# A change to a kernel

A Trainium2 kernel in raw Bass. Each change is traced through the code before it is run; then its result is given, and at the end why.

## The inputs

From the reference program:

~~~python
D_MODEL = 1024
BATCH = 1
SEQ = 1024
DEPTH = 1
DEC_BATCH = 8
DEC_SEQ = 4
PAST_LEN = 1024
PAGE_SIZE = 128
HEAD_DIM = 64
N_HEADS_A = D_MODEL // HEAD_DIM
D_ATTN = N_HEADS_A * HEAD_DIM
DILATED_BRANCHES = ((128, 1), (512, 4), (2048, 16))
MAX_WINDOW = max(w for w, _ in DILATED_BRANCHES)
BLK = 128
ATTN_SCALE = HEAD_DIM ** -0.5
N_BUCKETS = 32
MAX_EXACT = N_BUCKETS // 2
MAX_DISTANCE = MAX_WINDOW
SSM_HEAD_DIM = 64
N_HEADS_S = D_MODEL // SSM_HEAD_DIM
D_SSM = N_HEADS_S * SSM_HEAD_DIM
SSM_GROUPS = 2
D_STATE = 128
CONV_WIDTH = 4
CONV_DIM = D_SSM + 2 * SSM_GROUPS * D_STATE
SSD_CHUNK = 128
D_MIX = D_ATTN + D_SSM
D_IN_PROJ = 3 * D_ATTN + D_SSM + CONV_DIM + N_HEADS_S
D_FF = 4 * D_MODEL
EPS = 1e-6
kernel_name = 'hymba_dilated_ssd_decoder_step'
_drawn_inputs = setup_inputs
def setup_inputs(seed: int = 0) -> dict:
    key = jax.random.key(seed)
    ks = jax.random.split(key, 24)
    nrm = jax.random.normal
    win_buf = min(MAX_WINDOW, PAST_LEN)
    def gain(k, n):
        return 1.0 + 0.05 * nrm(k, (DEPTH, n), jnp.float32)
    dt0 = jnp.exp(jax.random.uniform(ks[12], (DEPTH, N_HEADS_S), jnp.float32, math.log(1e-3), math.log(1e-1)))
    return {
        'x_prompt': nrm(ks[0], (BATCH, SEQ, D_MODEL), jnp.float32),
        'x_sample': nrm(ks[1], (DEC_BATCH, DEC_SEQ, D_MODEL), jnp.float32),
        'cache_attn_k': nrm(ks[2], (DEPTH, DEC_BATCH, win_buf, N_HEADS_A, HEAD_DIM), jnp.float32),
        'cache_attn_v': nrm(ks[3], (DEPTH, DEC_BATCH, win_buf, N_HEADS_A, HEAD_DIM), jnp.float32),
        'state_conv': nrm(ks[4], (DEPTH, DEC_BATCH, CONV_WIDTH - 1, CONV_DIM), jnp.float32),
        'state_ssm': 0.1 * nrm(ks[5], (DEPTH, DEC_BATCH, N_HEADS_S, SSM_HEAD_DIM, D_STATE), jnp.float32),
        'norm_mix': gain(ks[6], D_MODEL),
        'w_in': nrm(ks[7], (DEPTH, D_MODEL, D_IN_PROJ), jnp.float32) * D_MODEL ** -0.5,
        'q_norm': gain(ks[8], HEAD_DIM),
        'k_norm': gain(ks[9], HEAD_DIM),
        'rel_bias': 0.5 * nrm(ks[10], (N_BUCKETS, N_HEADS_A), jnp.float32),
        'conv_w': nrm(ks[11], (DEPTH, CONV_WIDTH, CONV_DIM), jnp.float32) * CONV_WIDTH ** -0.5,
        'conv_b': 0.01 * nrm(ks[13], (DEPTH, CONV_DIM), jnp.float32),
        'dt_bias': dt0 + jnp.log(-jnp.expm1(-dt0)),
        'a_log': jnp.log(jax.random.uniform(ks[14], (DEPTH, N_HEADS_S), jnp.float32, 1.0, 16.0)),
        'd_skip': 1.0 + 0.1 * nrm(ks[15], (DEPTH, N_HEADS_S), jnp.float32),
        'ssm_norm': gain(ks[16], D_SSM),
        'w_out': nrm(ks[17], (DEPTH, D_MIX, D_MODEL), jnp.float32) * D_MIX ** -0.5,
        'norm_ffn': gain(ks[18], D_MODEL),
        'w_up': nrm(ks[19], (DEPTH, D_MODEL, D_FF), jnp.float32) * D_MODEL ** -0.5,
        'w_down': nrm(ks[20], (DEPTH, D_FF, D_MODEL), jnp.float32) * D_FF ** -0.5,
    }
def setup_inputs(seed=0):
    import zlib
    import numpy as np
    out = dict(_drawn_inputs(seed))
    spreads = {}
    factors = {'q_norm': 8.0, 'conv_b': 2.808}
    for name, (base, spread) in spreads.items():
        noise = np.random.default_rng([zlib.crc32(name.encode()), seed]).standard_normal(out[name].shape)
        drawn = base * np.exp(spread * noise) if base else spread * noise
        out[name] = jnp.asarray(drawn.astype(out[name].dtype))
    for name, factor in factors.items():
        out[name] = (out[name] * factor).astype(out[name].dtype)
    return out
~~~

## The kernel

This version passes the check below. Parts that the changes do not touch are left out, as marked.

~~~python
import math
from contextlib import ExitStack
from dataclasses import dataclass
import numpy as np
import concourse.bass as bass
from concourse import mybir
from concourse.alu_op_type import AluOpType as ALU
ACT = mybir.ActivationFunctionType
F32 = mybir.dt.float32
F32R = mybir.dt.float32r
AX = mybir.AxisListType.X
P = 128
D = 1024
KD = D // P
SEQ = 1024
NT = SEQ // P
NB_DEC, T_DEC = 8, 4
NS = NB_DEC * T_DEC
# ... lines 19 to 22 left out
NH = D // HD
NPAIR = NH // 2
XBC = 1536
# ... lines 26 to 29 left out
QK_TILES, XBC_TILES, Z_TILES = 2 * KD, XBC // P, KD
# ... lines 31 to 52 left out
C_IDENT, C_UPPER, C_LOWER, C_ONES, C_HEADONE = 0, P, 2 * P, 3 * P, 4 * P
# ... lines 54 to 93 left out
        self.primed, self.sems, self.stack = primed, [], ExitStack()
# ... lines 95 to 97 left out
        self.dram = dram
# ... lines 99 to 106 left out
    def sems(self, name, n=1):
        stack = self.part.stack if self.part else self.stack
        made = [stack.enter_context(self.nc.semaphore(f"{name}{i}")) for i in range(n)]
        if self.part:
            self.part.sems += made
            if self.part.primed:
                self.unprimed += made
        return made if n > 1 else made[0]
# ... lines 115 to 130 left out
    def c(self, start, width, rows=P):
        return self.const[0:rows, start:start + width]
# ... lines 133 to 139 left out
    dram = kit.dram
# ... lines 141 to 148 left out
class Ring:
    def __init__(self, kit, mem):
        def sb(n, d=F32):
            return mem.enter_context(kit.nc.sbuf_tensor(n, [P, 2, D], d))
        self.raw = sb("w_raw")
        self.hi, self.lo = (sb(n, F32R)[:].rearrange("p j (k m) -> p j k m", k=KD) for n in ("w_hi", "w_lo"))
        self.loaded = kit.sems("w_loaded", 2)
        self.hi_made, self.split = kit.sems("w_hi"), kit.sems("w_split")
        self.made = kit.sems("proj_made")
    def load(self, eng, dram, n):
        if n >= 2:
            eng.wait_ge(self.split, max(2 * (n - 1), 3))
        eng.dma_start(self.raw[:, n % 2, :], dram["w_feat"][n]).then_inc(self.loaded[n % 2], 16)
    def split_part(self, kit, pool, n, half, parts):
        j, ks = n % 2, slice(half * KD // parts, (half + 1) * KD // parts)
        raw = self.raw[:, j, :].rearrange("p (k m) -> p k m", k=KD)[:, ks, :]
        if half == 0:
            pool.wait_ge(self.loaded[j], 16 * (n // 2 + 1))
# ... lines 167 to 173 left out
    def cast_half(self, kit, pool, n, half):
        j, ks = n % 2, slice(half * KD // 2, (half + 1) * KD // 2)
        raw = self.raw[:, j, :].rearrange("p (k m) -> p k m", k=KD)[:, ks, :]
        if half == 0:
            pool.wait_ge(self.loaded[j], 16 * (n // 2 + 1))
# ... lines 179 to 188 left out
    def split_first(self, kit, pool, n, half):
        ks = slice(half * KD // 2, (half + 1) * KD // 2)
        raw = self.raw[:, n, :].rearrange("p (k m) -> p k m", k=KD)[:, ks, :]
        if half == 0:
            pool.wait_ge(self.loaded[n], 16)
# ... lines 194 to 204 left out
def project(kit, block, opened, small, ring, x_hi, x_lo, x_rinv, neg_a):
    nc, dram = kit.nc, kit.dram
# ... lines 207 to 210 left out
    with ExitStack() as mem:
        def sb(n, s, d=F32):
            return mem.enter_context(nc.sbuf_tensor(n, s, d))
# ... lines 214 to 241 left out
        x_hi_made, x_lo_made, x_squared, x_added = (kit.sems(f"x_{n}") for n in ("hi", "lo", "squared", "added"))
        x_summed, x_rooted, x_inverted, x_floored = (kit.sems(f"x_{n}") for n in ("summed", "rooted", "inverted", "floor"))
        dist_made, dist_copied, zeroed, q_scaled = (kit.sems(n) for n in ("dist_made", "dist_copied", "proj_zeroed",
                                                                          "q_scaled"))
        evicted, squared, sq_split, summed, floored, rooted, inverted, normed = (kit.sems(f"qk_{n}") for n in (
# ... lines 247 to 258 left out
        def _(sp):
# ... lines 260 to 264 left out
            sp.dma_start(bias[:], dram["dt_bias"].partition_broadcast(P)).then_inc(dt_loaded, 16)
            sp.dma_start(neg_a[:], dram["a_log"].partition_broadcast(P)).then_inc(dt_loaded, 16)
# ... lines 267 to 310 left out
        def _(pool):
            def split_v(o, part):
# ... lines 313 to 324 left out
            def split_sq(t):
                pool.wait_ge(squared, t + 1)
# ... lines 327 to 457 left out
        def _(act):
# ... lines 459 to 477 left out
            def square(t):
# ... lines 479 to 483 left out
                act.activation(sq[:], raw[:, t % 3, :], ACT.Square).then_inc(squared, 1)
# ... lines 485 to 562 left out
        def _(dve):
            dve.memset(rel_aug[NBUCKET:NBUCKET + 1, :], 1.0).then_inc(ones_set, 1)
            dve.memset(rtok[:], 1.0).then_inc(zeroed, 1)
            dve.memset(dt_raw[:, NT, :], 0.0).then_inc(zeroed, 1)
# ... lines 567 to 582 left out
            dve.wait_ge(zeroed, 2)
# ... lines 584 to 618 left out
            def keep_dt(n):
# ... lines 620 to 623 left out
                if t == 0:
                    dve.wait_ge(dt_loaded, 32)
                    dve.wait_ge(zeroed, 2)
# ... lines 627 to 655 left out
HALF = NT // 2
# ... lines 657 to 669 left out
def weave(kit, block, opened, v_copied, store_rest, opening, ring, x_hi, x_lo, x_rinv, neg_a):
    nc, dram = kit.nc, kit.dram
# ... lines 672 to 725 left out
    for d in range(ND):
        evict_at.setdefault(made_at[d], []).append(d)
        last = made_at[d]
        if d < NX:
            free = sorted(range(last + 1, last + 6), key=lambda n: (busy[n], n))[0:WIDTH]
            for t, n in enumerate(sorted(free)):
                tap_at.setdefault(n, []).append((d, t))
                busy[n] += 1.3
                last = n
# ... lines 735 to 740 left out
    with ExitStack() as mem:
        def sb(n, s, d=F32):
            return mem.enter_context(nc.sbuf_tensor(n, s, d))
# ... lines 744 to 870 left out
        def _(pe):
# ... lines 872 to 924 left out
            def values(m, h, g, b):
                last = b == HALF * (g + 1) - 1
# ... lines 927 to 965 left out
        def _(dve):
# ... lines 967 to 1042 left out
            def gate(d):
                if d == ND - 1:
                    for g, (c, w) in enumerate(GROUPS):
                        dve.wait_ge(tanhed, d + g + 1)
                        dve.scalar_tensor_tensor(out=half[:, c:c + w], in0=th[:, c:c + w], scalar=1.0,
                                                 in1=half[:, c:c + w], op0=ALU.add, op1=ALU.mult).then_inc(activated, 1)
                else:
                    w = CONV if d < NX else NTOK
                    dve.wait_ge(tanhed, d + 1)
                    dve.scalar_tensor_tensor(out=half[:, 0:w], in0=th[:, 0:w], scalar=1.0, in1=half[:, 0:w],
                                             op0=ALU.add, op1=ALU.mult).then_inc(activated, 1)
            def split_v(h):
# ... lines 1055 to 1084 left out
        def _(act):
# ... lines 1086 to 1103 left out
            def cast_k(h, part):
                cols = columns(part)
# ... lines 1106 to 1109 left out
                act.activation(k_two[:, cols], k_raw[:, cols], ACT.Copy).then_inc(qk_cast, 1)
            def cast_q(part, rows):
                cols = columns(part)
                act.activation(q_high[rows, cols], q_raw[0:HD, cols], ACT.Copy).then_inc(qk_cast, 1)
            def cast_q_low(part):
                cols = columns(part)
                act.activation(q_low[0:HD, cols], q_raw[HD:P, cols], ACT.Copy).then_inc(qk_cast, 1)
            def cast_v(h):
                act.wait_ge(v_loaded, 16 * (h // 2 + 1))
                if h >= 2:
                    act.wait_ge(multiplied, TICKS * (h - 1))
                act.activation(v_two[:, h % 2, :, 0:HD], v_raw[:, :, h % 2 * HD:(h % 2 + 1) * HD],
                               ACT.Copy).then_inc(v_cast, 1)
# ... lines 1123 to 1162 left out
            act.dma_start(dram["cum_rows"], cum_t).then_inc(opening.rows_stored, 16)
# ... lines 1164 to 1235 left out
        def sb(n, s):
            return mem.enter_context(kit.nc.sbuf_tensor(n, s, F32))
# ... lines 1238 to 1241 left out
HQ = NH // QUARTERS
WQ = HQ * HD
class Ahead:
    def __init__(self, kit, mem, sems):
        def sb(n, s):
            return mem.enter_context(kit.nc.sbuf_tensor(n, s, F32))
        self.w_raw, self.stage = sb("wo_raw", [P, 2, D]), sb("stage", [P, 3, NTOK])
        self.o_tok = sb("sa_otok", [P, WQ])
        self.xbc, self.zT, self.dt = sb("ss_xbc", [P, XBC_TILES, NS]), sb("ss_z", [P, KD, NS]), sb("ss_dt", [NS, NH])
        self.dt_quarters = sb("ss_dt4", [P, HQ])
        self.w_loaded, self.a_loaded, self.loaded = sems
# ... lines 1253 to 1257 left out
    def load(self, sp, dram):
# ... lines 1259 to 1262 left out
        sp.dma_start(self.xbc[:], dram["xbc"][:, SEQ:NTOK].rearrange("(f p) t -> p f t", p=P)).then_inc(self.loaded, 16)
        sp.dma_start(self.zT[:], dram["z"][:, SEQ:NTOK].rearrange("(f p) t -> p f t", p=P)).then_inc(self.loaded, 16)
        sp.dma_start(self.dt[:], dram["dt"][SEQ:NTOK, :]).then_inc(self.loaded, 16)
        for j in range(QUARTERS):
            sp.dma_start(self.dt_quarters[j * NS:(j + 1) * NS, :],
                         dram["dt"][SEQ:NTOK, j * HQ:(j + 1) * HQ]).then_inc(self.loaded, 16)
# ... lines 1269 to 1273 left out
def mixers(kit, block, opening, woven, ahead, skip, y_all, y_sums):
    nc, dram = kit.nc, kit.dram
    R = NH * T_DEC
    NC = NT
    KB = NPAIR // KP
    VS = 3
    with ExitStack() as mem:
        def sb(n, s, d=F32):
            return mem.enter_context(nc.sbuf_tensor(n, s, d))
# ... lines 1283 to 1285 left out
        zT, b_tok = sb("ssd_z", [P, KD, P]), sb("ssd_btok", [P, 2 * P])
        q_all, bias, bias_new = sb("sa_q", [P, NPAIR, NS]), sb("sa_bias", [R, NKEYS]), sb("sa_biasnew", [R, T_DEC])
        low, den, rden = sb("sa_min", [R, 1]), sb("sa_den", [R, 1]), sb("sa_rden", [P, 1])
        xdt, grown_1, xbc_odd = sb("ssd_xdt", [P, D]), sb("ssd_grown1", [P, NH // 2, P]), sb("ssd_xbc1", [P, XBC_TILES, P])
# ... lines 1290 to 1294 left out
        mixm, xbc, grown = (mixm_even, mixm_odd), (xbc_even, xbc_odd), (grown_0, grown_1)
        with nc.sbuf_tensor("sa_v", [P, VT, D], F32) as v:
            pass
# ... lines 1298 to 1303 stand in the diff
        misc_ps, in_odd_ps, t_ps = ps("ssd_misc", 512), ps("ssd_in1", 512), ps("sa_t", 512)
# ... lines 1305 to 1319 stand in the diff
            "common", "newloaded", "qloaded", "placed", "newbias"))
        (k_used, biased, exped, inverted, spread, p_flipped, p_kept, p_split, v_cast, v_split, v_used, owned,
         gathered, o_kept) = (
            kit.sems(f"sa_{n}") for n in (
                "kused", "biased", "exped", "inverted", "spread", "pflipped", "pkept", "psplit", "vcast",
# ... lines 1325 to 1331 stand in the diff
        mixed.scores, mixed.chunks, mixed.values = KB * NB_DEC, NC, VT * NB_DEC
        def heads(ap):
            return ap.rearrange("p (h c) -> p h c", c=HD)
        def per_head(ap, w=HD):
            return ap.unsqueeze(2).broadcast_to([P, ap.shape[1], w])
        def half(g):
            return slice(g * 512, (g + 1) * 512)
        def norm_ps(n):
            return off_ps if n + 1 < NC else misc_ps
        @block.sync
        def _(sp):
            def load_chunk(n):
                j, cols = n % 2, slice(n * P, (n + 1) * P)
# ... lines 1345 to 1365 stand in the diff
                        sp.wait_ge(k_used, KB * (b - 1) + u + 1)
                    sp.dma_start(kT[:, u, :, 0:FAR + DENSE],
# ... lines 1368 to 1383 left out
            sp.dma_start(bias[:, 0:NKEY], dram["bias_sample"]).then_inc(common, 16)
            sp.wait_ge(opening.rows_stored, 16)
# ... lines 1386 to 1399 stand in the diff
            load_z(0)
            sp.wait_ge(woven.tail_stored, 16)
# ... lines 1402 to 1415 stand in the diff
            sp.wait_ge(state_summed, 2 * NC)
# ... lines 1417 to 1419 left out
        def _(pe):
# ... lines 1421 to 1434 left out
            def sample_turn(b):
# ... lines 1436 to 1441 left out
                pe.transpose(t_ps[0:3 * NS, VT * R:NKT * R], probs[:, VT * P:NKEYS + 2 * NS],
                             kit.c(C_IDENT, R, R)).then_inc(p_flipped, 1)
            def sample_values(b, t):
# ... lines 1445 to 1448 left out
                pe.wait_ge(v_cast, u + 1 if u < VS else u + 2)
                pe.wait_ge(v_split, u + 1 if u < VS else u + 2)
# ... lines 1451 to 1476 left out
            def turn_x(n, g):
                if g == 0:
                    pe.wait_ge(loaded[n % 2], 16 * (n // 2 + 1))
                if 2 * n + g:
                    pe.wait_ge(x_kept, 2 * n + g)
                for f in range(4):
                    mm = pe.transpose(x_ps[:, f * P:(f + 1) * P], xbc[n % 2][:, 4 * g + f, :], kit.c(C_IDENT, P))
                mm.then_inc(x_turned, 1)
            def norm_sums(n):
                pe.wait_ge(sq_summed, 2 * (n + 1))
                if n + 1 < NC:
                    pe.wait_ge(state_summed, 2 * (n + 2))
                else:
                    pe.wait_ge(mix_made, 4 * NC)
# ... lines 1491 to 1494 left out
            def states(n, g):
                if 2 * n + g:
                    pe.wait_ge(state_summed, 2 * n + g)
# ... lines 1498 to 1503 left out
                          stop=True).then_inc(state_made, 1)
# ... lines 1505 to 1512 stand in the diff
                    if f % 2 == 0:
                        pe.wait_ge(mix_made, 4 * n + 2 * g + f // 2 + 1)
                    def out(r):
# ... lines 1516 to 1523 stand in the diff
                mm.then_inc(in_made, 1)
            def chunk_start(n):
                j = n % 2
                pe.wait_ge(loaded[j], 16 * (n // 2 + 1))
                if n >= 1:
                    pe.wait_ge(btok_kept, n)
                    pe.wait_ge(mix_made, 4 * n)
                for g in range(2):
                    pe.transpose(misc_ps[:, g * P:(g + 1) * P], xbc[j][:, KD + g, :], kit.c(C_IDENT, P))
                for g in range(2):
                    mm = pe.matmul(misc_ps[:, (2 + g) * P:(3 + g) * P], xbc[j][:, KD + g, :],
                                   xbc[j][:, KD + 2 + g, :], start=True, stop=True)
# ... lines 1536 to 1542 left out
            turn_x(0, 0)
            turn_x(0, 1)
            chunk_start(0)
            sample_turn(0)
            for n in range(NC):
                if n:
# ... lines 1549 to 1555 left out
                    inner(n, 1)
                    if n + 1 < NC:
# ... lines 1558 to 1563 stand in the diff
                    states(n, 1)
                    inner(n, 1)
                sample_values(n, 0)
                if n == 0:
# ... lines 1568 to 1584 stand in the diff
        @block.gpsimd
        def _(pool):
            def place(b):
                if b:
                    pool.wait_ge(k_used, KB * b)
                for h in range(2):
# ... lines 1591 to 1593 left out
                    cols = bass.AP(rows.tensor, rows.offset + h * T_DEC,
                                   [list(rows.ap[0]), [R + 2 * T_DEC, NPAIR], [1, T_DEC]])
                    pool.tensor_copy(cols, q_all[h * HD:(h + 1) * HD, :, b * T_DEC:(b + 1) * T_DEC]).then_inc(placed, 1)
# ... lines 1597 to 1604 left out
            def weigh_x(n):
# ... lines 1606 to 1608 left out
                pool.tensor_tensor(heads(xw[:]), heads(xdt[:]), per_head(decays[:, 1, n, :]), ALU.mult).then_inc(xw_made, 1)
            def sum_squares(n):
                by_group = sq[:].rearrange("p (g f) t -> p g f t", g=2)
                pool.wait_ge(squared, n + 1)
# ... lines 1613 to 1615 left out
            def grow(n, g):
                pool.wait_ge(grown_exp, 2 * n + g - 1)
                pool.wait_ge(loaded[n % 2], 16 * (n // 2 + 1))
                pool.tensor_tensor(grown[g][:], grown[g][:],
                                   xbc[n % 2][:, KD + 2 + g, :].unsqueeze(1).broadcast_to([P, NH // 2, P]),
                                   ALU.mult).then_inc(grown_made, 1)
            def decay(n, g):
                pool.wait_ge(in_made, 2 * n + g + 1)
                pool.wait_ge(state_summed, 2 * n + g - 1)
# ... lines 1625 to 1627 left out
            pool.memset(q_diag[:], 0.0).then_inc(zeroed, 1)
            pool.wait_ge(q_loaded, 16 * (KB + 1))
            pool.wait_ge(zeroed, 1)
            place(0)
            pool.wait_ge(common, 16)
            pool.tensor_copy(bias_new[:], bias[:, FAR + DENSE:NKEY]).then_inc(zeroed, 1)
            pool.wait_ge(zeroed, 2)
            pool.memset(bias[:, FAR + DENSE + T_DEC:NKEYS], -NEG).then_inc(zeroed, 1)
            pool.wait_ge(zeroed, 3)
            new_bias(0)
            pool.wait_ge(woven.multiplied, TICKS * NH)
# ... lines 1639 to 1650 stand in the diff
                    new_bias(n)
                if n + 1 < NC:
# ... lines 1653 to 1656 left out
                if n + 1 < NC:
                    grow(n + 1, 0)
# ... lines 1659 to 1673 stand in the diff
                act.wait_ge(seg_low, 4 * (4 * n + q + 1))
# ... lines 1675 to 1681 stand in the diff
            def segment_next(n, q):
                act.wait_ge(grown_exp, 2 * n + q // 2 - 1)
                segment(n, q)
# ... lines 1685 to 1699 left out
            def cast_v(b, t):
                u = VT * b + t
                act.wait_ge(v_loaded[t], 16 * (b + 1))
                if u >= VS:
                    act.wait_ge(v_used, u - VS + 1)
                act.activation(v_hi[:, u % VS, :], v[:, t, :], ACT.Copy).then_inc(v_cast, 1)
            def exponent(b):
                act.wait_ge(biased, 2 * b + 2)
                act.activation(probs[:, NKEYS:].rearrange("p (s k) -> p s k", s=2),
                               probs[:, NKEYS - NS:NKEYS].unsqueeze(1).broadcast_to([R, 2, NS]), ACT.Exp, bias=low[:],
                               scale=-1.0).then_inc(exped, 1)
                act.wait_ge(exped, 2 * b + 1)
# ... lines 1712 to 1721 stand in the diff
            woven.act_tail()
            segment(0, 2)
# ... lines 1724 to 1726 left out
            act.wait_ge(woven.o_kept, 2 * NH)
            for j in range(2):
# ... lines 1729 to 1744 stand in the diff
                    keep_probs(n)
                spread_den(n)
                if n + 1 < NC:
                    keep_b(n + 1)
                    cast_v(n, 3)
                    cast_v(n, 4)
                    grow_exp(n + 1, 1)
                    segment_next(n + 1, 2)
                    segment_next(n + 1, 3)
            mixed.act_tail = square, cast_v
        @block.vector
        def _(dve):
            def mix(n, q):
                m = mixm[n % 2][:, 4 * q:4 * q + 4, :]
                dve.wait_ge(seg_exp, 4 * n + q + 1)
                dve.wait_ge(cb_masked, n + 1)
                dve.tensor_tensor(m, m, cb[:, q // 2, :].unsqueeze(1).broadcast_to([P, 4, P]),
                                  ALU.mult).then_inc(mix_made, 1)
            def mask_cb(n):
# ... lines 1764 to 1781 stand in the diff
                    dve.wait_ge(xw_made, n)
                    dve.wait_ge(in_made, 2 * n)
                dve.tensor_tensor(heads(xdt[:, half(g)]), heads(x_ps[:]), per_head(dt[:, n, 8 * g:8 * g + 8]),
                                  ALU.mult).then_inc(x_kept, 1)
            def add_state(n, g):
                dve.wait_ge(state_made, 2 * n + g + 1)
                if n == 0:
# ... lines 1789 to 1792 left out
                    dve.tensor_copy(state[:, half(g)], off_ps[:]).then_inc(state_summed, 1)
                    return
                dve.wait_ge(state_decayed, 2 * n + g - 1)
                dve.tensor_tensor(state[:, half(g)], state[:, half(g)], off_ps[:], ALU.add).then_inc(state_summed, 1)
            def keep_norm(n):
# ... lines 1798 to 1820 left out
            def split_v(b, t):
                u = VT * b + t
                dve.wait_ge(v_cast, u + 1 if u < VS else u + 2)
                dve.tensor_tensor(v_lo[:, t, :], v[:, t, :], v_hi[:, u % VS, :].bitcast(F32),
                                  ALU.subtract).then_inc(v_split, 1)
            def split_new():
                dve.wait_ge(v_cast, VS + 1)
                dve.tensor_tensor(new_stack[NS:2 * NS, :], own[NS:2 * NS, :], new_stack[NS:2 * NS, :].bitcast(F32),
                                  ALU.subtract).then_inc(v_split, 1)
            def keep_own(b):
# ... lines 1831 to 1836 left out
            def keep_out(b):
# ... lines 1838 to 1844 left out
            weigh(0, 0)
            weigh(0, 1)
# ... lines 1847 to 1851 left out
            mix(0, 3)
            for n in range(NC):
# ... lines 1854 to 1867 stand in the diff
                    add_state(n, 1)
                else:
                    add_state(0, 0)
                    invert(0)
# ... lines 1872 to 1893 stand in the diff
    sums, sq = y_sums[:, 0, :], y_sums[:, 1, :]
    QS = KD * KD
# ... lines 1896 to 1901 left out
    with ExitStack() as mem:
        def sb(n, s, d=F32):
            return mem.enter_context(nc.sbuf_tensor(n, s, d))
        w_raw, stage, xbc, zT, dt = ahead.w_raw, ahead.stage, ahead.xbc, ahead.zT, ahead.dt
        with ExitStack() as early:
            def sb(n, s, d=F32):
                return early.enter_context(nc.sbuf_tensor(n, s, d))
            state = sb("ss_state", [P, 3, D])
            x_tok, xdt, xw = sb("ss_x", [P, WQ]), sb("ss_xdt", [P, WQ]), sb("ss_xw", [P, WQ])
        def sb(n, s, d=F32):
            return mem.enter_context(nc.sbuf_tensor(n, s, d))
# ... lines 1913 to 1919 left out
        kit.m_at = nc.sbuf_base
# ... lines 1921 to 1923 left out
        with ExitStack() as early:
            def sb(n, s, d=F32):
                return early.enter_context(nc.sbuf_tensor(n, s, d))
            sq_s, b_tok, cb = sb("ys_sq", [P, KD, NS]), sb("ss_btok", [P, P]), sb("ss_cb", [P, NS])
            b_own, mixm = sb("ss_bown", [P, 2, P]), sb("ss_m", [P, HQ, NS])
# ... lines 1929 to 1939 left out
        w_loaded, a_loaded, loaded = ahead.w_loaded, ahead.a_loaded, ahead.loaded
# ... lines 1941 to 1947 left out
        squared, summed = kit.sems("h_squared"), kit.sems("h_summed")
# ... lines 1949 to 2049 left out
        def _(pool):
            pool.wait_ge(mixed.k_used, mixed.scores)
# ... lines 2052 to 2091 left out
        def _(sp):
# ... lines 2093 to 2107 left out
                sp.dma_start(state[:, b % 3, :], dram["state_in"][b]).then_inc(state_loaded[b % 3], 16)
            for k in range(3, KD):
# ... lines 2110 to 2116 stand in the diff
            load_x(0)
            load_x(1)
# ... lines 2119 to 2215 left out
        def _(pe):
# ... lines 2217 to 2231 left out
            def carried(b):
                pe.wait_ge(owned, b + 1)
                pe.wait_ge(state_loaded[b % 3], 16 * (b // 3 + 1))
                if b == 0:
                    pe.wait_ge(seg_exp, 1)
# ... lines 2237 to 2240 left out
            def grown(b, second):
# ... lines 2242 to 2250 left out
                    mm = pe.matmul(in_ps[:, j * WQ:(j + 1) * WQ], b_own[quarter(j), b % 2, :], xw[quarter(j), :],
                                   start=True, stop=True)
# ... lines 2253 to 2259 stand in the diff
                step(k, (0, 1))
                if k == 1:
                    sample_gather(last)
                if k == 3:
                    turn_out()
                if k == 5:
                    norm_sums(last)
            pe.wait_ge(mixed.o_kept, NB_DEC)
            pe.wait_ge(mixed.norm_kept, mixed.chunks)
            pe.wait_ge(loaded, 112)
            for half in range(2):
                for j in range(QUARTERS):
                    mm = pe.matmul(in_ps[quarter(j), half * P:(half + 1) * P], xbc[:, 2 * j + half, :], kit.c(C_IDENT, P),
# ... lines 2273 to 2275 left out
            for j in range(QUARTERS):
                pe.matmul(misc_ps[quarter(j), 0:P], xbc[:, KD + j // 2, :], kit.c(C_IDENT, P), start=True, stop=True)
            for j in range(QUARTERS):
                mm = pe.matmul(misc_ps[quarter(j), P:P + NS], xbc[:, KD + j // 2, :], xbc[:, KD + 2 + j // 2, :],
# ... lines 2280 to 2294 left out
            for q in range(QS):
# ... lines 2296 to 2299 left out
                if q == KD:
                    pe.wait_ge(mix_made, 1)
# ... lines 2302 to 2307 left out
                    mm.then_inc(in_made, 1)
# ... lines 2309 to 2454 left out
        def _(act):
# ... lines 2456 to 2458 left out
            square, cast_v = mixed.act_tail
            act.wait_ge(mixed.k_used, mixed.scores)
            act.wait_ge(mixed.in_made, 2 * mixed.chunks - 1)
            act.wait_ge(mixed.mix_made, 4 * mixed.chunks)
            cast_a(0)
            act.wait_ge(mixed.state_made, 2 * mixed.chunks)
# ... lines 2465 to 2468 left out
            act.wait_ge(mixed.in_made, 2 * mixed.chunks)
            act.wait_ge(mixed.v_used, mixed.values)
# ... lines 2471 to 2474 left out
            act.wait_ge(mixed.gathered, NB_DEC + 1)
# ... lines 2476 to 2484 left out
            act.activation(mixm[:].rearrange("p h t -> p (h t)"), off_ps[:, 0:HQ * NS], ACT.Exp).then_inc(seg_exp, 1)
# ... lines 2486 to 2509 left out
            def square(o):
# ... lines 2511 to 2517 left out
                act.activation(square_at(o), h[:, o, :], ACT.Square).then_inc(squared, 1)
# ... lines 2519 to 2660 left out
        def _(dve):
# ... lines 2662 to 2678 left out
            def own_rows(b):
# ... lines 2680 to 2683 left out
                dve.tensor_tensor(c_own[:, b % 2], xbc[:, KD + 2:KD + 4, :],
                                  kit.c(C_BMASK + b * NS, NS).unsqueeze(1).broadcast_to([P, 2, NS]), ALU.mult)
                dve.tensor_tensor(b_own[:, b % 2, :], b_tok[:], kit.c(C_BROW + b, 1).broadcast_to([P, P]),
# ... lines 2687 to 2700 left out
            def scale(k):
                dve.wait_ge(y_rooted, 2 + 4 * (k // (KD // 2) + 1))
# ... lines 2703 to 2709 stand in the diff
            split_v(last, 3)
            keep_norm(last - 1)
# ... lines 2712 to 2718 stand in the diff
                split_a(k)
            keep_norm(last)
# ... lines 2721 to 2725 left out
            dve.wait_ge(loaded, 112)
            dve.tensor_tensor(dta[:], dt[:], neg_a[0:NS, :], ALU.mult).then_inc(dta_made, 1)
            dve.wait_ge(dta_made, 1)
            dve.tensor_tensor(steps[:], kit.c(C_UPPER_S, NS, NS).unsqueeze(1).broadcast_to([NS, NH, NS]),
                              per_head(dta[:], NS, NS), ALU.mult).then_inc(steps_made, 1)
            dve.tensor_tensor(dta_own[:], dta[:].unsqueeze(1).broadcast_to([NS, NB_DEC, NH]),
                              per_head(kit.c(C_BROW, NB_DEC, NS), NS, NH, NB_DEC), ALU.mult).then_inc(steps_made, 1)
            dve.wait_ge(kept, 2)
            dve.tensor_tensor(quarter_heads(xdt[:]), quarter_heads(x_tok[:]), per_head(ahead.dt_quarters[:], P, HD, HQ),
# ... lines 2735 to 2738 left out
            dve.wait_ge(seg_exp, 1)
            dve.tensor_tensor(mixm[:], mixm[:], cb[:].unsqueeze(1).broadcast_to([P, HQ, NS]), ALU.mult).then_inc(mix_made, 1)
# ... lines 2741 to 2744 left out
            for q in range(KD - 1, QS):
                if q % KD == KD - 1 and q < QS - 1:
                    evict(q // KD)
                if q == KD:
                    dve.wait_ge(in_made, 1)
# ... lines 2750 to 2763 left out
                if q == max(STATE_AT):
                    dve.wait_ge(off_made, NB_DEC)
                    dve.wait_ge(in_made, 1)
# ... lines 2767 to 2770 left out
                    dve.tensor_tensor(y[:], y[:], xdt[:], ALU.add).then_inc(finish, 2)
                if q == TURN_AT:
# ... lines 2773 to 2778 left out
                    dve.tensor_tensor(yT, yT, zT[:], ALU.mult).then_inc(finish, 1)
# ... lines 2780 to 2801 left out
            def add_square(o):
                dve.wait_ge(squared, o + 1)
# ... lines 2804 to 2817 left out
            def scale_x(k):
                dve.wait_ge(stat_rooted, 2)
                dve.wait_ge(squared, k + 1)
# ... lines 2821 to 3107 left out
PAR_MIX, PAR_Q, PAR_K, PAR_FFN, PAR_SSM, PAR_SKIP = (KD * n for n in range(6))
PAR_END = 6 * KD
def build(nc, dram):
    with ExitStack() as stack:
        kit = Kit(nc, stack, dram)
        small = stack.enter_context(nc.sbuf_tensor("params", [P, PAR_END], F32))
        neg_a = stack.enter_context(nc.sbuf_tensor("neg_a", [P, NH], F32))
        skip = small[:, PAR_SKIP:PAR_SKIP + KD]
        kit.scan_at = nc.sbuf_base
# ... lines 3117 to 3132 left out
        y_sums = stack.enter_context(nc.sbuf_tensor("y_sums", [P, 2, NTOK], F32))
        kit.low_at = nc.sbuf_base
        ahead = Ahead(kit, stack, ahead_sems)
        second = kit.open_part()
        mixed = mixers(kit, block, start_of_scan, woven, ahead, skip, h, y_sums)
# ... lines 3138 to 3147 left out
def lay_out(a):
    f = {k: np.asarray(v) for k, v in a.items()}
    w_in = f["w_in"][0]
    q, k, v, z, xbc, dt = np.split(w_in, [D, 2 * D, 3 * D, 4 * D, 4 * D + XBC], axis=1)
# ... lines 3152 to 3191 left out
    arrays, dram = {}, {}
    for name, a in lay_out(inputs).items():
        arrays[f"in_{name}"] = a
        dram[name] = nc.dram_tensor(f"in_{name}", a.shape, F32, kind="ExternalInput").ap()
    for name, shape in _OUTS.items():
        dram[name] = nc.dram_tensor(f"out_{name}", shape, F32, kind="ExternalOutput").ap()
    for name, shape in _SCRATCH.items():
        dram[name] = nc.dram_tensor(f"tmp_{name}", shape, F32).ap()
# ... lines 3200 to 3217 left out
~~~

## The check

Each version is built for the chip and then run in the instruction-level simulator with its race detector on. The run must end, and the outputs must be finite and agree with the reference within bounds. A version can fail by a data race, a semaphore race, a deadlock, NaN or inf, wrong values, a read of memory that it has not written, or a refusal by the build. The simulator fills memory that was never written with NaN and refuses most reads of bytes that still belong to an earlier tile.

## Change 1, to the kernel above

~~~diff
--- before.py
+++ after.py
@@ -1298,6 +1298,7 @@
         v_lo, v_hi = sb("sa_vlo", [P, VT, D], F32R), sb("sa_vhi", [P, VS, D], F32R)
         state, new_stack = sb("ssd_state", [P, D]), sb("sa_vnew", [P, D], F32R)
         sq, own = sb("ssd_sq", [P, KD, P]), sb("sa_own", [P, D])
+        skip_diag = sb("ssd_skipdiag", [P, KD, P])
         o_tok = ahead.o_tok
         x_ps, in_ps, off_ps = (ps(f"ssd_{n}", 512) for n in ("xturn", "in", "off"))
         s_ps = ps("sa_s", 1024)
@@ -1305,15 +1306,15 @@
         y_ps = in_ps, in_odd_ps
         cb = misc_ps[:, 2 * P:4 * P].rearrange("p (g t) -> p g t", g=2)
         mixed = Mixed()
-        loaded, rows_loaded = kit.sems("ssd_loaded", 2), kit.sems("ssd_rows", 2)
+        loaded, rows_loaded = kit.sems("ssd_loaded", 2), kit.sems("ssd_rows", 4)
         z_loaded = kit.sems("ssd_zloaded")
         (zeroed, x_turned, bcb_made, x_kept, xdt_made, xw_made, btok_kept, cb_masked,
-         seg_low, seg_exp, mix_made, in_made, grown_exp, grown_made, y_skipped,
+         seg_low, seg_exp, mix_made, in_made, grown_exp, grown_made,
          state_made, state_decayed, state_summed, gated, squared, sq_summed, normed, norm_kept, stored) = (
              kit.sems(f"ssd_{n}") for n in (
                  "zeroed", "xturned", "bcb", "xkept", "xdtdone", "xwdone", "btokkept",
                  "cbmasked", "seglow", "segexp", "mixdone", "indone", "grownexp", "growndone",
-                 "yskipped", "stdone", "stdecayed", "stsummed", "gated", "squared",
+                 "stdone", "stdecayed", "stsummed", "gated", "squared",
                  "sqsummed", "normsum", "normkept", "stored"))
         k_loaded, v_loaded = kit.sems("sa_kloaded", KB), kit.sems("sa_vloaded", VT)
         common, new_loaded, q_loaded, placed, new_biased = (kit.sems(f"sa_{n}") for n in (
@@ -1325,7 +1326,7 @@
                 "vsplit", "vused", "owned", "gathered", "okept"))
         mixed.state_made = state_made
         mixed.k_used, mixed.in_made, mixed.mix_made = k_used, in_made, mix_made
-        mixed.state_summed, mixed.y_skipped, mixed.gated = state_summed, y_skipped, gated
+        mixed.state_summed, mixed.gated = state_summed, gated
         mixed.normed, mixed.norm_kept, mixed.v_used, mixed.owned, mixed.o_kept = normed, norm_kept, v_used, owned, o_kept
         mixed.stored, mixed.v_split, mixed.gathered = stored, v_split, gathered
         mixed.t_ps = t_ps
@@ -1345,21 +1346,22 @@
                 if n >= 2:
                     sp.wait_ge(x_turned, 2 * (n - 1))
                     sp.wait_ge(bcb_made, n - 1)
-                    sp.wait_ge(y_skipped, 2 * (n - 1))
+                    sp.wait_ge(gated, 2 * (n - 1))
                 if n >= 3:
                     sp.wait_ge(grown_made, 2 * (n - 2))
                 sp.dma_start(xbc[j][:], dram["xbc"][:, cols].rearrange("(f p) t -> p f t", p=P)).then_inc(loaded[j], 16)
             def load_z(n):
                 if n:
-                    sp.wait_ge(gated, n)
+                    sp.wait_ge(gated, 2 * n)
                 sp.dma_start(zT[:], dram["z"][:, n * P:(n + 1) * P].rearrange("(f p) t -> p f t", p=P)
                              ).then_inc(z_loaded, 16)
-            def load_rows(n):
+            def load_rows(n, g):
+                hs = slice(8 * g, 8 * g + 8)
                 if n >= 2:
-                    sp.wait_ge(in_made, 2 * (n - 1))
-                sp.dma_start(mixm[n % 2][:].rearrange("p h t -> p (h t)"),
-                             dram["cum_rows"][n * NH:(n + 1) * NH, :].rearrange("h t -> (h t)").partition_broadcast(P)
-                             ).then_inc(rows_loaded[n % 2], 16)
+                    sp.wait_ge(in_made, 2 * (n - 2) + g + 1)
+                sp.dma_start(mixm[n % 2][:, hs, :].rearrange("p h t -> p (h t)"),
+                             dram["cum_rows"][n * NH + 8 * g:n * NH + 8 * g + 8, :].rearrange("h t -> (h t)").partition_broadcast(P)
+                             ).then_inc(rows_loaded[2 * (n % 2) + g], 16)
             def load_k(b):
                 for u in range(KB):
                     if b >= 1:
@@ -1386,14 +1388,16 @@
             sp.wait_ge(woven.biased, NT * NH)
             sp.wait_ge(woven.flipped, TICKS * NH)
             sp.wait_ge(woven.feat_stored, woven.xbc_stores)
-            load_rows(0)
+            load_rows(0, 0)
+            load_rows(0, 1)
             load_chunk(0)
             sp.wait_ge(woven.multiplied, TICKS * NH)
             load_v(0)
             woven.store_last(sp)
             for i in range(3):
                 sp.dma_start(own[i * NS:(i + 1) * NS, :], dram["v"][SEQ:NTOK, :]).then_inc(new_loaded, 16)
-            load_rows(1)
+            load_rows(1, 0)
+            load_rows(1, 1)
             sp.wait_ge(woven.ring.made, woven.dense)
             load_chunk(1)
             sp.wait_ge(woven.feat_stored, woven.stores)
@@ -1402,14 +1406,15 @@
             for j in range(2):
                 sp.wait_ge(woven.mix_stored[j], 16 * NPAIR)
             for n in range(NC):
+                if n + 2 < NC:
+                    load_rows(n + 2, 0)
                 if n + 1 < NC:
                     load_k(n + 1)
-                if n:
-                    load_z(n)
                 if n + 2 < NC:
                     load_chunk(n + 2)
-                    load_rows(n + 2)
+                    load_rows(n + 2, 1)
                 if n + 1 < NC:
+                    load_z(n + 1)
                     load_v(n + 1)
                 if n == NC - 2:
                     ahead.load(sp, dram)
@@ -1505,8 +1510,10 @@
             def inner(n, g):
                 if g == 0:
                     pe.wait_ge(x_kept, 2 * n + 2)
+                if n == 0:
+                    pe.wait_ge(zeroed, 6)
                 if n:
-                    pe.wait_ge(y_skipped, 2 * n + g - 1)
+                    pe.wait_ge(gated, 2 * n + g - 1)
                     pe.wait_ge(grown_made, 2 * n + g - 1)
                     pe.wait_ge(state_summed, 2 * n + g - 1)
                 for f in range(4):
@@ -1516,8 +1523,10 @@
                         return y_ps[g][r * HD:(r + 1) * HD, f * P:(f + 1) * P]
                     def cols(r):
                         return slice((8 * g + 2 * f + r) * HD, (8 * g + 2 * f + r + 1) * HD)
+                    pe.matmul(y_ps[g][:, f * P:(f + 1) * P], skip_diag[:, 4 * g + f, :], xbc[n % 2][:, 4 * g + f, :],
+                              start=True, stop=False)
                     for r in range(2):
-                        mm = pe.matmul(out(r), xdt[:, cols(r)], mixm[n % 2][:, 8 * g + 2 * f + r, :], start=True, stop=(n == 0))
+                        mm = pe.matmul(out(r), xdt[:, cols(r)], mixm[n % 2][:, 8 * g + 2 * f + r, :], start=False, stop=(n == 0))
                     if n:
                         for r in range(2):
                             mm = pe.matmul(out(r), state[:, cols(r)], grown[g][:, 2 * f + r, :], start=False, stop=True)
@@ -1558,6 +1567,8 @@
                         chunk_start(n + 1)
                     sample_turn(n)
                     states(n, 1)
+                    if n + 1 < NC:
+                        turn_x(n + 1, 0)
                 else:
                     states(n, 0)
                     inner(n, 0)
@@ -1568,17 +1579,17 @@
                     chunk_start(n + 1)
                 sample_values(n, 1)
                 if n + 1 < NC:
-                    turn_x(n + 1, 0)
+                    turn_x(n + 1, 1 if n else 0)
                 sample_values(n, 2)
                 if n == 0:
-                    pe.wait_ge(zeroed, 5)
+                    pe.wait_ge(zeroed, 6)
                     pe.wait_ge(v_cast, VS + 1)
                     pe.wait_ge(v_split, VS + 1)
                 sample_new_values(n)
-                if n + 1 < NC:
-                    turn_x(n + 1, 1)
                 if n:
                     norm_sums(n - 1)
+                else:
+                    turn_x(1, 1)
                 sample_values(n, 3)
                 sample_values(n, 4)
             mixed.pe_tail = sample_gather, turn_out, norm_sums
@@ -1639,12 +1650,14 @@
             pool.wait_ge(woven.ring.made, woven.dense)
             pool.memset(p_new[3 * NS:P, :].bitcast(F32), 0.0).then_inc(zeroed, 1)
             pool.wait_ge(zeroed, 4)
+            pool.tensor_tensor(skip_diag[:], kit.c(C_IDENT, P).unsqueeze(1).broadcast_to([P, KD, P]),
+                               skip[:].unsqueeze(2).broadcast_to([P, KD, P]), ALU.mult).then_inc(zeroed, 1)
             weigh_x(0)
             pool.wait_ge(woven.tail_stored, 16)
             pool.wait_ge(woven.feat_stored, woven.stores)
             pool.wait_ge(xw_made, 1)
             pool.memset(new_stack[3 * NS:P, :].bitcast(F32), 0.0).then_inc(zeroed, 1)
-            pool.wait_ge(zeroed, 5)
+            pool.wait_ge(zeroed, 6)
             for n in range(NC):
                 if n:
                     decay(n, 0)
@@ -1659,15 +1672,16 @@
                     weigh_x(n + 1)
                     grow(n + 1, 1)
                 if n == 1:
-                    pool.wait_ge(rows_loaded[0], 32)
+                    for g in range(2):
+                        pool.wait_ge(rows_loaded[g], 32)
                     kit.clear(pool)
             mixed.sum_squares = sum_squares
         @block.scalar
         def _(act):
             def segment(n, q):
                 m = mixm[n % 2]
-                if q == 0:
-                    act.wait_ge(rows_loaded[n % 2], 16 * (n // 2 + 1))
+                if q % 2 == 0:
+                    act.wait_ge(rows_loaded[2 * (n % 2) + q // 2], 16 * (n // 2 + 1))
                 for h in range(4 * q, 4 * q + 4):
                     act.activation(m[:, h, :], m[:, h, :], ACT.Relu, bias=cum[:, n, h:h + 1],
                                    scale=-1.0).then_inc(seg_low, 1)
@@ -1675,7 +1689,7 @@
                 act.activation(m[:, 4 * q:4 * q + 4, :], m[:, 4 * q:4 * q + 4, :], ACT.Exp,
                                scale=-1.0).then_inc(seg_exp, 1)
             def grow_exp(n, g):
-                act.wait_ge(rows_loaded[n % 2], 16 * (n // 2 + 1))
+                act.wait_ge(rows_loaded[2 * (n % 2) + g], 16 * (n // 2 + 1))
                 if n >= 2:
                     act.wait_ge(in_made, 2 * n + g - 1)
                 act.activation(grown[g][:], mixm[n % 2][:, 8 * g:8 * g + 8, :], ACT.Exp).then_inc(grown_exp, 1)
@@ -1712,10 +1726,9 @@
                 act.activation(probs[:, 0:NKEYS], probs[:, 0:NKEYS], ACT.Exp, bias=low[:], scale=-1.0,
                                accum_out=den[:]).then_inc(exped, 1)
             def square(n):
-                act.wait_ge(gated, n + 1)
+                act.wait_ge(gated, 2 * n + 2)
                 if n:
                     act.wait_ge(normed, n)
-                act.wait_ge(y_skipped, 2 * n + 2)
                 act.activation(sq[:], y_all[:, :, n * P:(n + 1) * P], ACT.Square).then_inc(squared, 1)
             segment(0, 0)
             segment(0, 1)
@@ -1729,16 +1742,24 @@
                 act.wait_ge(woven.mix_stored[j], 16 * NPAIR)
             keep_probs(0)
             for n in range(NC):
-                for t in range(VS):
-                    cast_v(n, t)
-                if n == 0:
+                cast_v(n, 0)
+                if n:
+                    if n + 1 < NC:
+                        grow_exp(n + 1, 0)
+                        segment_next(n + 1, 0)
+                    cast_v(n, 1)
+                    cast_v(n, 2)
+                    if n + 1 < NC:
+                        segment_next(n + 1, 1)
+                else:
+                    cast_v(0, 1)
+                    cast_v(0, 2)
                     act.wait_ge(new_loaded, 48)
                     act.wait_ge(woven.feat_stored, woven.stores)
                     act.activation(new_stack[0:3 * NS, :], own[0:3 * NS, :], ACT.Copy).then_inc(v_cast, 1)
-                if n + 1 < NC:
-                    grow_exp(n + 1, 0)
-                    segment_next(n + 1, 0)
-                    segment_next(n + 1, 1)
+                    grow_exp(1, 0)
+                    segment_next(1, 0)
+                    segment_next(1, 1)
                 if n:
                     exponent(n)
                     square(n - 1)
@@ -1764,18 +1785,11 @@
                 dve.wait_ge(btok_kept, n + 1)
                 dve.tensor_tensor(cb, cb, kit.c(C_UPPER, P).unsqueeze(1).broadcast_to([P, 2, P]),
                                   ALU.mult).then_inc(cb_masked, 1)
-            def add_skip(n, g):
+            def gate(n, g):
                 dve.wait_ge(in_made, 2 * n + g + 1)
-                for f in range(4 * g, 4 * g + 4):
-                    op = dve.scalar_tensor_tensor(out=y_all[:, f, n * P:(n + 1) * P], in0=xbc[n % 2][:, f, :],
-                                                  scalar=skip[:, f:f + 1], in1=y_ps[g][:, f % 4 * P:(f % 4 + 1) * P],
-                                                  op0=ALU.mult, op1=ALU.add)
-                op.then_inc(y_skipped, 1)
-            def gate(n):
-                dve.wait_ge(y_skipped, 2 * n + 2)
-                yt = y_all[:, :, n * P:(n + 1) * P]
                 dve.wait_ge(z_loaded, 16 * (n + 1))
-                dve.tensor_tensor(yt, yt, zT[:], ALU.mult).then_inc(gated, 1)
+                dve.tensor_tensor(y_all[:, 4 * g:4 * g + 4, n * P:(n + 1) * P], y_ps[g][:].rearrange("p (f t) -> p f t", f=4),
+                                  zT[:, 4 * g:4 * g + 4, :], ALU.mult).then_inc(gated, 1)
             def weigh(n, g):
                 dve.wait_ge(x_turned, 2 * n + g + 1)
                 if n and g == 0:
@@ -1854,14 +1868,13 @@
                 if n:
                     mix(n, 2)
                     mix(n, 3)
-                    add_skip(n, 0)
+                    gate(n, 0)
                     split_v(n, 0)
                     split_v(n, 1)
-                    gate(n - 1)
                     softmax_min(n)
                     keep_out(n - 1)
                     add_state(n, 0)
-                    add_skip(n, 1)
+                    gate(n, 1)
                     invert(n)
                     split_v(n, 2)
                     split_probs(n)
@@ -1872,22 +1885,25 @@
                     split_v(0, 0)
                     add_state(0, 1)
                     split_v(0, 1)
-                    add_skip(0, 0)
+                    gate(0, 0)
                     split_v(0, 2)
-                    add_skip(0, 1)
+                    gate(0, 1)
                     split_new()
                 if n + 1 < NC:
                     mask_cb(n + 1)
+                    if n:
+                        weigh(n + 1, 0)
                     split_v(n, 3)
-                    weigh(n + 1, 0)
+                    weigh(n + 1, 1 if n else 0)
                     split_v(n, 4)
-                    weigh(n + 1, 1)
+                    if n == 0:
+                        weigh(1, 1)
                     mix(n + 1, 0)
                     mix(n + 1, 1)
                     if n:
                         keep_norm(n - 1)
                     keep_own(n)
-            mixed.dve_tail = keep_own, gate, keep_out, keep_norm, split_v
+            mixed.dve_tail = keep_own, keep_out, keep_norm, split_v
     return mixed
 def outward(kit, block, mixed, ahead, spent, neg_a, skip, gain, gain_ffn, h, y_sums):
     nc, dram = kit.nc, kit.dram
@@ -2110,7 +2126,7 @@
                 sp.wait_ge(a_lo_made, k - 2)
                 ahead.load_a(sp, dram, k)
                 if k == KD - 1:
-                    sp.wait_ge(mixed.gated, mixed.chunks)
+                    sp.wait_ge(mixed.gated, 2 * mixed.chunks)
                     sp.wait_ge(mixed.in_made, 2 * mixed.chunks)
                     for b in range(3):
                         load_state(b)
@@ -2253,7 +2269,7 @@
                 mm.then_inc(state_made, 1)
             sample_gather, turn_out, norm_sums = mixed.pe_tail
             last = mixed.chunks - 1
-            pe.wait_ge(mixed.y_skipped, 2 * mixed.chunks)
+            pe.wait_ge(mixed.gated, 2 * mixed.chunks)
             pe.wait_ge(mixed.state_summed, 2 * mixed.chunks)
             for k in range(KD):
                 pe.wait_ge(a_lo_made, k + 1)
@@ -2703,7 +2719,7 @@
                 dve.scalar_tensor_tensor(out=h[:, k, 0:SEQ], in0=h[:, k, 0:SEQ], scalar=gain[:, k:k + 1],
                                          in1=y_sums[:, k // (KD // 2), 0:SEQ], op0=ALU.mult,
                                          op1=ALU.mult).then_inc(y_scaled, 1)
-            keep_own, gate, keep_out, keep_norm, split_v = mixed.dve_tail
+            keep_own, keep_out, keep_norm, split_v = mixed.dve_tail
             last = mixed.chunks - 1
             split_a(0)
             split_a(1)
@@ -2712,7 +2728,6 @@
             split_v(last, 4)
             keep_own(last)
             split_a(2)
-            gate(last)
             keep_out(last)
             split_a(3)
             for k in range(4, KD):
~~~

### Trace

1. The hunks in order.
 - Allocation: `skip_diag`, [P, 8, 128] F32, 4 KiB per partition, after `own`.
 - Semaphores: `ssd_rows` grows from 2 to 4 and `y_skipped` disappears, a net gain of one.
 - SP: `load_chunk` waits on `gated`, `load_z` on `2 * n`, `load_rows` moves half a chunk, and the loop order changes.
 - PE: `inner` gains a diagonal matmul and takes `start=False` on the xdt ones; `turn_x` and `norm_sums` move; `zeroed` waits become 6.
 - Pool: builds `skip_diag`, a sixth `zeroed` increment; waits on two row semaphores before `kit.clear`.
 - ACT: per-half row waits, casts interleaved with segments.
 - DVE: `add_skip` is gone, `gate` works per group from PSUM, `weigh` moves.
 - `outward`: `gated` to 16, `gate` out of the tail.

2. Is the new product right? `skip_diag[k, f, m]` is ident[k, m] times skip[k, f]. Since a matmul gives lhsT.T @ rhs, the output is skip[m, f] * x[m, t], exactly the old scaled term. `gate` then multiplies the sum by z: (y + skip x) z, as before. The Pool product reads and writes only SBUF, with broadcast shapes [P, 8, 128] on both sides.

3. Does accumulation in `y_ps[g]` survive? The diagonal matmul writes 128 partitions by 128 columns with `start=True`. The Trainium skill's PSUM page says this clears bits across the whole 2 KiB bank on the quadrants written, then sets those written. The xdt matmuls at partitions 0-63 and 64-127 have `start=False`, so they find set bits and add; for n ≥ 1 the state matmuls add again. The next f clears the bits of earlier slices, but slice f has received all five writes by then. Data remain intact. Each group is closed before the next opens.

4. Is `skip_diag` ready at the first `inner`? Pool increments of `zeroed` are q_diag 1, bias_new 2, bias 3, p_new 4, skip_diag 5, new_stack 6. `pe.wait_ge(zeroed, 6)` in `inner(0, g)` requires all six. Pool reaches the sixth after `weigh_x(0)`, `tail_stored` and `feat_stored`. The PE calls `states(0, 0)` before `inner(0, 0)`, and x was turned before the loop. No printed wait on Pool's path needs `in_made`, so the earlier PE wait closes no cycle.

5. Who writes the operands? `kit.c(C_IDENT, P)` and `skip` are constant and parameter columns loaded during projection. Pool has by then passed `woven.ring.made`, which PE raises late. The loading wait itself is left out. What lay in the 4 KiB of `skip_diag` during the weave is also left out: the write follows `woven.multiplied` and `ring.made` but precedes `tail_stored`. The neighbour `own` is filled after `multiplied` and `store_last`, before SP's `ring.made` wait. No printed line puts a live weave buffer there. The space total cannot be formed from printed sizes.

6. Can `gate` race with PE on `y_ps`? `gate(n, g)` waits `in_made` 2n+g+1. `inner(n, g)` waits `gated` 2n+g-1, which is the count after `gate(n-1, g)`. For n=1, g=0 this is 1; n=4, g=1 gives 8; n=7, g=1 gives 14. The whole bank is protected. The DVE operand pair has only one PSUM input, and the output is fp32 in SBUF.

7. Does z arrive, and is it kept? `load_z(n+1)` waits `gated` 2n+2, so both halves of z(n) have been used. z(0) is loaded before the SP loop; z(1) in trip 0; z(7) in trip 6. `gate(1, 0)` wants `z_loaded` 32, and SP needs only `gated` 2 and `in_made` 2 for the preceding entries of that group. Those come from trip 0 of DVE and PE.

8. Is xbc kept until the diagonal matmul has read it? `load_chunk(2)` waits `gated` 2; `load_chunk(7)` waits 12, meaning `gate(5, 1)` and hence `inner(5, 1)`. The x transposes and B/C reads keep their own waits. That closes the new reader.

9. Are half rows consistent? `load_rows(2, 0)` waits `in_made` 1, `load_rows(2, 1)` waits 2, `load_rows(7, 1)` waits 2*5+2 = 12: each is completion of the `inner` reading those eight heads. ACT waits index 2*(n%2)+half, value 16*(n//2+1): n=2 asks 32 on indices 0 and 1, n=7 asks 64 on 2 and 3. Each semaphore has one DMA per parity turn. The next DMA comes only after the prior half passed through `inner`, so two in flight do not mix. Pool's wait for 32 on indices 0 and 1 matches rows(2).

10. Could SP now block itself? In trip n it first waits `in_made` 2n+1 before `load_k(n+1)`. `inner(n, 0)` needs mixes from the preceding DVE trip, `gated` 2n-1 and `grown_made` 2n-1. Keys for n+1 are not among those waits. The position of the score matmuls is left out, but scores for n use keys loaded in trip n-1.

11. A middle trip, n=3, on PE and DVE: could the moved transposes deadlock? PE does `states(3, 1)`, then `turn_x(4, 0)`, which asks `x_kept` 8, done by `weigh(3, 1)` in trip 2. After `sample_values(3, 1)`, `turn_x(4, 1)` asks `x_kept` 9 from `weigh(4, 0)`. DVE reaches that after `add_state(3, 1)` and `mask_cb(4)`, and asks `x_turned` 9, `xw_made` 4, `in_made` 8, all earlier. `mask_cb(4)` needs ACT's `keep_b(4)`, whose producer `chunk_start(4)` precedes `states(3, 1)` on PE. `weigh(4, 1)` then gets `x_turned` 10. The x_ps handover alternates at each step.

12. ACT in that trip: `cast_v(3, 0)` asks `v_used` 13, `cast_v(3, 2)` asks 15, both reached at the end of PE trip 2. `grow_exp(4, 0)` asks `in_made` 7, after `inner(3, 0)`, ahead of everything that awaits `exponent(3)`. `segment_next(4, 1)` asks `grown_exp` 7, just made. `square(2)` asks `gated` 6. PE's `norm_sums(2)` asks `sq_summed` 6 and `state_summed` 8, both available without PE's later values.

13. Trip 0 keeps the v order: casts 0, 1, 2, then the new stack as fourth increment; splits 0, 1, 2, then `split_new`. The u+2 offsets hold. `turn_x(1, 0)` and `turn_x(1, 1)` stay where they were.

14. The last trip issues `gate(7, 0)` and `gate(7, 1)` inside the loop, giving `gated` 16. `outward` waits for 16 on SP and PE, and `square(7)` asks 16. The tail tuples have matching lengths of four. No printed use of `y_skipped` or `add_skip` remains.

15. Weighing: counts, banks and order agree on every printed line. The riskiest new access is PE's read of `skip_diag`, closed by `pe.wait_ge(zeroed, 6)`; the remaining doubt is the unseen layout beneath that buffer and its space. The forecast is a pass.

Verdict before the run: it passes the check (chance of passing: 77 in 100).

### Result

The version passed the check. It also gave the right result on a Trainium2 chip.

## Why change 1 passed

A near version failed with a semaphore race:

~~~text
SemaphoreRace: Activation (I-12833) waits for semaphore $209 ssd_rows0 >= 16, which can be met by SP (I-11157) (incremented it to 16) and also by SP (I-11158) (incremented it to 32): on hardware the wait may pass after either.
~~~

From that version to this one:

~~~diff
--- before.py
+++ after.py
@@ -1307,5 +1307,5 @@
         cb = misc_ps[:, 2 * P:4 * P].rearrange("p (g t) -> p g t", g=2)
         mixed = Mixed()
-        loaded, rows_loaded = kit.sems("ssd_loaded", 2), kit.sems("ssd_rows", 2)
+        loaded, rows_loaded = kit.sems("ssd_loaded", 2), kit.sems("ssd_rows", 4)
         z_loaded = kit.sems("ssd_zloaded")
         (zeroed, x_turned, bcb_made, x_kept, xdt_made, xw_made, btok_kept, cb_masked,
@@ -1362,5 +1362,5 @@
                 sp.dma_start(mixm[n % 2][:, hs, :].rearrange("p h t -> p (h t)"),
                              dram["cum_rows"][n * NH + 8 * g:n * NH + 8 * g + 8, :].rearrange("h t -> (h t)").partition_broadcast(P)
-                             ).then_inc(rows_loaded[n % 2], 16)
+                             ).then_inc(rows_loaded[2 * (n % 2) + g], 16)
             def load_k(b):
                 for u in range(KB):
@@ -1673,5 +1673,6 @@
                     grow(n + 1, 1)
                 if n == 1:
-                    pool.wait_ge(rows_loaded[0], 64)
+                    for g in range(2):
+                        pool.wait_ge(rows_loaded[g], 32)
                     kit.clear(pool)
             mixed.sum_squares = sum_squares
@@ -1681,5 +1682,5 @@
                 m = mixm[n % 2]
                 if q % 2 == 0:
-                    act.wait_ge(rows_loaded[n % 2], 32 * (n // 2) + 8 * q + 16)
+                    act.wait_ge(rows_loaded[2 * (n % 2) + q // 2], 16 * (n // 2 + 1))
                 for h in range(4 * q, 4 * q + 4):
                     act.activation(m[:, h, :], m[:, h, :], ACT.Relu, bias=cum[:, n, h:h + 1],
@@ -1689,5 +1690,5 @@
                                scale=-1.0).then_inc(seg_exp, 1)
             def grow_exp(n, g):
-                act.wait_ge(rows_loaded[n % 2], 32 * (n // 2) + 16 * (g + 1))
+                act.wait_ge(rows_loaded[2 * (n % 2) + g], 16 * (n // 2 + 1))
                 if n >= 2:
                     act.wait_ge(in_made, 2 * n + g - 1)
~~~

The change loads each chunk's `cum_rows` as two half-chunk DMAs, so the row semaphores were where it could most easily break. Each half now has its own: `.then_inc(rows_loaded[2 * (n % 2) + g], 16)` over four semaphores. For chunk 0, `segment(0, 0)` waits for 16 on index 0, which only the g = 0 load raises. The next load on that index, `load_rows(2, 0)`, first waits `in_made` 1, hence after `inner(0, 0)`, which needs ACT's finished segments.

The near version put both halves on `rows_loaded[n % 2]` and waited `32 * (n // 2) + 8 * q + 16`. `load_rows(0, 0)` and `load_rows(0, 1)` are issued with no wait between them. The message says the wait for `ssd_rows0 >= 16` could be met by either of two SP increments; these are those loads, SP's first two on that semaphore.

The deciding rule is on the skill's DMA page: DMAs are not ordered on completion, and two in flight sharing one semaphore can satisfy a wait before the first has fully landed. The message applies that rule. On a chip the near version could read half-landed rows; not run there.

The other risk, Pool's new `skip_diag`, is held by `pe.wait_ge(zeroed, 6)` before PE's first read.

The trace in hindsight. Step 9 decided it: one semaphore per half and parity, and the next load on it held back by `in_made`. Its counts hold: 32 on indices 0 and 1 for n=2, 64 on 2 and 3 for n=7. Step 1's "a net gain of one" holds: two more row semaphores and one `y_skipped` fewer. Step 7 is false at "SP needs only": before `load_z(1)` SP also waits for `k_used` in `load_k(1)` and for `x_turned` 2 and `bcb_made` 1 in `load_chunk(2)`; its conclusion stands. Step 5 left the bytes under `skip_diag` and the space total open, and steps 10 and 11 rested on left-out PE and ACT lines; the pass settles these for the simulator, and the correct chip run agrees for the run made.

To carry over. When one DMA is split into several that may be in flight together, check that each wait on a partial count has a semaphore of its own, and that the next DMA on that semaphore is held until the consumer's wait has passed or until the increments which that wait counts have arrived.
